# A change to a kernel

A Trainium2 kernel in Tile for eight cores. Each change is traced through the code before it is run; then its result is given, and at the end why.

## The inputs

From the reference program:

~~~python
D_MODEL = 1024
BATCH = 1
SEQ = 1024
DEPTH = 4
N_MIXERS = 3
BLOCK_Q = 128
EPS = 1e-6
GLA_HEADS = 4
GLA_KEY_DIM = D_MODEL // 2
GLA_VAL_DIM = D_MODEL
GLA_DK = GLA_KEY_DIM // GLA_HEADS
GLA_DV = GLA_VAL_DIM // GLA_HEADS
GLA_GATE_RANK = 16
GLA_GATE_NORMALIZER = 16.0
GLA_CHUNK = 64
GLA_IN = 2 * GLA_KEY_DIM + 2 * GLA_VAL_DIM + GLA_GATE_RANK
MLA_HEADS = 16
MLA_Q_RANK = 256
MLA_KV_RANK = 128
MLA_NOPE = 128
MLA_ROPE = 64
MLA_V = 128
MLA_WIDTH = MLA_HEADS * MLA_V
MLA_IN = MLA_Q_RANK + MLA_KV_RANK + MLA_ROPE + MLA_WIDTH
ROPE_THETA = 10000.0
SB_HEADS = 16
SB_HEAD_DIM = 64
SB_WIDTH = SB_HEADS * SB_HEAD_DIM
SB_IN = 4 * SB_WIDTH
N_GLA_LAYERS = (DEPTH + 2) // 3
N_MLA_LAYERS = (DEPTH + 1) // 3
N_SB_LAYERS = DEPTH // 3
kernel_name = "interleaved_gla_mla_stickbreaking_trunk"
_drawn_inputs = setup_float32
def setup_float32(seed: int = 0) -> dict:
    key = jax.random.key(0)
    ks = jax.random.split(key, 20)
    def w(k, shape, fan_in):
        return jax.random.normal(k, shape, jnp.float32) * (fan_in ** -0.5)
    def gain(k, shape):
        return 1.0 + 0.01 * jax.random.normal(k, shape, jnp.float32)
    nA, nB, nC = N_GLA_LAYERS, N_MLA_LAYERS, N_SB_LAYERS
    return {
        "x": jax.random.normal(ks[0], (BATCH, SEQ, D_MODEL), jnp.float32),
        "norm_g": gain(ks[1], (DEPTH, D_MODEL)),
        "final_g": gain(ks[2], (D_MODEL,)),
        "gla_w_in": w(ks[3], (nA, D_MODEL, GLA_IN), D_MODEL),
        "gla_w_gate2": w(ks[4], (nA, GLA_GATE_RANK, GLA_KEY_DIM), GLA_GATE_RANK),
        "gla_b_gate": 0.1 * jax.random.normal(ks[5], (nA, GLA_KEY_DIM), jnp.float32),
        "gla_norm_g": gain(ks[6], (nA, GLA_DV)),
        "gla_w_out": w(ks[7], (nA, GLA_VAL_DIM, D_MODEL), GLA_VAL_DIM),
        "mla_w_in": w(ks[8], (nB, D_MODEL, MLA_IN), D_MODEL),
        "mla_q_norm_g": gain(ks[9], (nB, MLA_Q_RANK)),
        "mla_kv_norm_g": gain(ks[10], (nB, MLA_KV_RANK)),
        "mla_w_uq": w(ks[11], (nB, MLA_Q_RANK, MLA_HEADS * (MLA_NOPE + MLA_ROPE)), MLA_Q_RANK),
        "mla_w_ukv": w(ks[12], (nB, MLA_KV_RANK, MLA_HEADS * (MLA_NOPE + MLA_V)), MLA_KV_RANK),
        "mla_w_out": w(ks[13], (nB, MLA_WIDTH, D_MODEL), MLA_WIDTH),
        "sb_w_in": w(ks[14], (nC, D_MODEL, SB_IN), D_MODEL),
        "sb_w_out": w(ks[15], (nC, SB_WIDTH, D_MODEL), SB_WIDTH),
    }
def setup_float32(seed=0):
    import zlib
    import numpy as np
    out = dict(_drawn_inputs(seed))
    spreads = {}
    factors = {'norm_g': 2.99,
     'final_g': 5.568,
     'gla_norm_g': 6.571,
     'mla_q_norm_g': 8.0,
     'mla_kv_norm_g': 8.0}
    for name, (base, spread) in spreads.items():
        noise = np.random.default_rng([zlib.crc32(name.encode()), seed]).standard_normal(out[name].shape)
        drawn = base * np.exp(spread * noise) if base else spread * noise
        out[name] = __import__('jax').numpy.asarray(drawn.astype(out[name].dtype))
    for name, factor in factors.items():
        out[name] = (out[name] * factor).astype(out[name].dtype)
    return out
def setup_inputs():
    return {k: jnp.asarray(v).astype(jnp.bfloat16) for k, v in setup_float32(0).items()}
~~~

## The kernel

This version passes the check below.

~~~python
import contextlib
import numpy as np
import ml_dtypes
import concourse.bass as bass
from concourse import mybir
DT = mybir.dt.bfloat16
H = mybir.dt.float16
F32 = mybir.dt.float32
AF = mybir.ActivationFunctionType
ALU = mybir.AluOpType
AX = mybir.AxisListType
G8 = [list(range(8))]
MESH = ("core_a", "core_b", "hbm")
EPS = 1e-6
NEG = -1e30
def input_shard_spec():
    return {
        "x": (None, MESH, None),
        "mla_w_uq": (None, None, MESH),
        "mla_w_ukv": (None, None, MESH),
    }
def _bf(a):
    return np.ascontiguousarray(a).astype(ml_dtypes.bfloat16)
def _consts():
    i = np.arange(128)
    s, t = i[:, None], i[None, :]
    ident = np.eye(128)
    mid = np.where(t < 64, 31, 95)
    m1 = -((s <= t).astype(np.float64) - (s <= mid)) / 16.0
    sv = i[:, None]
    m2 = -np.concatenate(
        [sv <= 31, sv <= 95, sv > 31, sv > 95, (sv > 31) & (sv <= 63), (sv > 63) & (sv <= 95), sv >= 0, sv < 0], axis=1
    ).astype(np.float64) / 16.0
    cm = (s <= t).astype(np.float64)
    mla_neg = np.where(t > s, NEG, 0.0)
    sb_neg = np.where(t <= s, NEG, 0.0)
    ntri = np.where(s >= t, -1.0, 0.0)
    nones = -np.ones((128, 128))
    mend = -(s > t).astype(np.float64) / 16.0
    packed = np.concatenate([ident, 0.5 * ident, m1, cm, mla_neg, sb_neg, ntri, nones, mend, m2], axis=1)
    pos = np.arange(1024, dtype=np.float64)
    inv = 10000.0 ** (-np.arange(0, 64, 2, dtype=np.float64) / 64)
    ang = pos[:, None] * inv[None, :]
    c, sn = np.cos(ang), np.sin(ang)
    c64 = np.concatenate([c, c], axis=1)
    s64 = np.concatenate([-sn, sn], axis=1)
    tab_tok = np.concatenate([c64, s64], axis=1)
    tab_t = 192.0 ** -0.5 * np.concatenate([np.tile(c64.T, (2, 1)), np.tile(s64.T, (2, 1))], axis=1)
    id16 = np.concatenate([ident, 0.5 * ident, 512.0 * ident, 8.0 * ident], axis=1)
    return _bf(packed), tab_tok.astype(np.float16), tab_t.astype(np.float16), id16.astype(np.float16)
class K:
    pass
def kernel(tc, ins, outs):
    nc = tc.nc
    with (
        tc.sbuf_pool(name="wts", bufs=1) as wp,
        tc.sbuf_pool(name="act", bufs=1) as ap,
        tc.sbuf_pool(name="work", bufs=2) as kp,
    ):
        ET = mybir.EngineType
        with tc.manual_schedule(engines={ET.PE, ET.Activation, ET.DVE, ET.Pool}):
            _build(tc, nc, ins, outs[0], wp, ap, kp)
def _build(tc, nc, ins, out, wp, ap, kp):
    packed, tab_tok, tab_t, id16 = _consts()
    d_id16 = nc.inline_tensor(id16, name="c_id16")
    d_pack = nc.inline_tensor(packed, name="c_pack")
    d_tok = nc.inline_tensor(tab_tok, name="c_tok")
    d_tabt = nc.inline_tensor(tab_t, name="c_tabt")
    pid = nc.sync.partition_id()
    cur = K()
    @contextlib.contextmanager
    def banks(n1, n2, ns=0):
        with tc.psum_pool(name="ps", bufs=1, reuse_waits="tile") as pp:
            cur.pp, cur.n1, cur.n2, cur.ns = pp, n1, n2, ns
            yield
    def b1(shape, dt=F32):
        return cur.pp.tile(shape, dt, name="b1", tag="b1", bufs=cur.n1)
    def bs(shape, dt=F32):
        return cur.pp.tile(shape, dt, name="bs", tag="bs", bufs=cur.ns)
    def b2(shape, dt=F32):
        return cur.pp.tile(shape, dt, name="b2", tag="b2", bufs=cur.n2)
    x = ap.tile([128, 1024], F32, name="x")
    dummy = ap.tile([128, 1], F32, name="dummy")
    dumo = ap.tile([128, 1], F32, name="dumo")
    nc.vector.memset(dummy[:], 0.0)
    def preload(func):
        nc.scalar.activation(dumo[:], dummy[:], func)
    preload(AF.Softplus)
    xb = kp.tile([128, 1024], DT, name="xb", tag="h", bufs=1)
    nc.sync.dma_start(out=xb[:], in_=ins["x"][0])
    cst = wp.tile([128, 1160], DT, name="cst")
    cst16 = wp.tile([128, 512], H, name="cst16")
    ident, _, m1, cm, mla_neg, sb_neg, ntri, nones, mend = (cst[:, 128 * i:128 * i + 128] for i in range(9))
    m2 = cst[:, 1152:1160]
    ident16, hident, xident, oident = (cst16[:, 128 * i:128 * i + 128] for i in range(4))
    inflight = []
    cfg = K()
    cfg.depth = 4
    def wload(out, in_):
        i = nc.sync.dma_start(out=out, in_=in_)
        if len(inflight) >= cfg.depth:
            tc.add_manual_dep(i.ins, inflight[-cfg.depth].ins.name,
                              mybir.DependencyInfo(mybir.DependencyClass.Sync, mybir.DependencyReason.DATA),
                              reason="bounded loads in flight")
        inflight.append(i)
        return i
    def bcast_row(src, n, name):
        t = wp.tile([128, n], DT, name=name)
        nc.sync.dma_start(out=t[:], in_=src.to_broadcast([128, n]))
        return t
    gB = [None] * 5
    def load_gain(i):
        src = ins["norm_g"][i:i + 1, :] if i < 4 else ins["final_g"][:].unsqueeze(0)
        t = wp.tile([128, 1024], DT, name="gain", tag="gain", bufs=2)
        (nc.sync.dma_start if i == 0 else wload)(out=t[:], in_=src.to_broadcast([128, 1024]))
        gB[i] = t
    def s2(i, shape, dt=DT):
        return kp.tile(shape, dt, name=f"s2_{i}", tag=f"s2_{i}", bufs=1)
    load_gain(0)
    nc.sync.dma_start(out=cst16[:], in_=d_id16[:, :])
    def load_gla(j, w):
        win = ins["gla_w_in"][j].rearrange("(k p) n -> p k n", p=128)
        w.a = wp.tile([128, 8, 16], DT, name="gla_a", tag="gla_a")
        small = nc.sync
        small.dma_start(out=w.a[:], in_=win[:, :, 3072:3088])
        w.g2 = wp.tile([17, 512], DT, name="gla_g2", tag="gla_g2")
        small.dma_start(out=w.g2[0:16], in_=ins["gla_w_gate2"][j])
        small.dma_start(out=w.g2[16:17], in_=ins["gla_b_gate"][j:j + 1, :])
        w.gn = wp.tile([128, 256], DT, name="gla_gn", tag="gla_gn")
        w.part = [None] * 4
        for i, lo, n in ((1, 512, 512), (2, 1024, 1024), (0, 0, 512), (3, 2048, 1024)):
            t = wp.tile([128, 8, n], DT, name=f"gla_w{i}", tag=f"gla_w{i}")
            st = 1024 // n
            for k in range(0, 8, st):
                wload(out=t[:, k:k + st], in_=win[:, k:k + st, lo:lo + n])
            w.part[i] = t
            if i == 1 and j == 0 or i == 3 and j == 1:
                if j == 0:
                    wload(out=cst[:], in_=d_pack[:, :])
                nc.sync.dma_start(out=w.gn[:], in_=ins["gla_norm_g"][j:j + 1, :].to_broadcast([128, 256]))
    def load_gla_out(w, j, tag_out):
        w.out = wp.tile([128, 8, 1024], DT, name="gla_out", tag=tag_out)
        wo = ins["gla_w_out"][j].rearrange("(k p) n -> p k n", p=128)
        for k in range(8):
            wload(out=w.out[:, k], in_=wo[:, k])
    def load_mla():
        w = K()
        win = ins["mla_w_in"][0].rearrange("(k p) n -> p k n", p=128)
        w.lat = wp.tile([128, 8, 512], DT, name="mla_lat", tag="mla_lat")
        for k in range(0, 8, 2):
            wload(out=w.lat[:, k:k + 2, 0:448], in_=win[:, k:k + 2, 0:448])
        w.uq = wp.tile([128, 2, 384], DT, name="mla_uq")
        wload(out=w.uq[:], in_=ins["mla_w_uq"][0].rearrange("(k p) n -> p k n", p=128))
        w.ukv = wp.tile([128, 512], DT, name="mla_ukv")
        nc.sync.dma_start(out=w.ukv[:], in_=ins["mla_w_ukv"][0])
        w.gq = bcast_row(ins["mla_q_norm_g"][0:1, :], 256, "gq")
        w.gkv = bcast_row(ins["mla_kv_norm_g"][0:1, :], 128, "gkv")
        w.tok = wp.tile([128, 128], H, name="tabtok")
        nc.sync.dma_start(out=w.tok[:], in_=d_tok[bass.ds(pid * 128, 128), :])
        w.tab = wp.tile([128, 2048], H, name="tabt")
        wload(out=w.tab[:], in_=d_tabt[:, :])
        w.g = []
        for i in range(2):
            t = wp.tile([128, 8, 1024], DT, name=f"mla_g{i}", tag=f"slotC{i}")
            for c in range(0, 1024, 512):
                for k in range(0, 8, 2):
                    wload(out=t[:, k:k + 2, c:c + 512],
                          in_=win[:, k:k + 2, 448 + 1024 * i + c:960 + 1024 * i + c])
            w.g.append(t)
        w.out = []
        wo = ins["mla_w_out"][0].rearrange("(k p) n -> p k n", p=128)
        for i in range(8):
            t = wp.tile([128, 2, 1024], DT, name=f"mla_out{i}", tag=f"slotD{i}")
            for k in range(2):
                wload(out=t[:, k], in_=wo[:, 2 * i + k])
            w.out.append(t)
        return w
    def mla_swaps(w):
        nc.gpsimd.tensor_copy(w.lat[:, :, 448:480], w.lat[:, :, 416:448])
        nc.gpsimd.tensor_copy(w.lat[:, :, 480:512], w.lat[:, :, 384:416])
        w.qr = wp.tile([128, 2, 128], DT, name="mla_qr")
        w.qs = wp.tile([128, 2, 128], DT, name="mla_qs")
        for h in range(2):
            o = 192 * h + 128
            nc.gpsimd.tensor_copy(w.qr[:, :, 64 * h:64 * h + 64], w.uq[:, :, o:o + 64])
            nc.gpsimd.tensor_copy(w.qs[:, :, 64 * h:64 * h + 32], w.uq[:, :, o + 32:o + 64])
            nc.gpsimd.tensor_copy(w.qs[:, :, 64 * h + 32:64 * h + 64], w.uq[:, :, o:o + 32])
    sbw = ins["sb_w_in"][0].rearrange("(k p) n -> p k n", p=128)
    def load_sb_qkv(w):
        def cols(dst, lo, n):
            st = 1024 // n
            for k in range(0, 8, st):
                wload(out=dst[:, k:k + st], in_=sbw[:, k:k + st, lo:lo + n])
        w.k = wp.tile([128, 8, 1024], DT, name="sb_k", tag="gla_w2")
        cols(w.k, 1024, 1024)
        w.q = wp.tile([128, 8, 1024], DT, name="sb_q", tag="gla_w3")
        cols(w.q, 0, 1024)
        w.v = []
        for i in range(2):
            w.v.append(wp.tile([128, 8, 512], DT, name=f"sb_v{i}", tag=f"gla_w{i}"))
            cols(w.v[i], 2048 + 512 * i, 512)
    def load_sb_g(w):
        w.g = wp.tile([128, 8, 1024], DT, name="sb_g", tag="slotC0")
        for k in range(8):
            wload(out=w.g[:, k], in_=sbw[:, k, 3072:4096])
    def load_sb_out(w):
        w.out = wp.tile([128, 8, 1024], DT, name="sb_out", tag="slotB")
        wo = ins["sb_w_out"][0].rearrange("(k p) n -> p k n", p=128)
        for k in range(8):
            wload(out=w.out[:, k], in_=wo[:, k])
    wg0 = K()
    load_gla(0, wg0)
    load_gla_out(wg0, 0, "slotB")
    cfg.depth = 3
    load_gain(1)
    wm = load_mla()
    ws = K()
    nhalf = ap.tile([128, 4], F32, name="nhalf")
    nc.vector.memset(nhalf[:], -0.5)
    SPL = [(0, 512), (512, 256), (768, 256)]
    def rstd_of(ssq, n, width):
        ms = kp.tile([128, n], F32, name="ms", tag="ms", bufs=4)
        nc.vector.tensor_scalar(ms[:], ssq, 1.0 / width, EPS, op0=ALU.mult, op1=ALU.add)
        r = kp.tile([128, n], F32, name="rstd", tag="rstd", bufs=4)
        nc.gpsimd.tensor_tensor(out=r[:], in0=ms[:], in1=nhalf[:, 0:n], op=ALU.pow)
        return r
    class Norm:
        def __init__(self, gb):
            self.gb = gb
            self.ssq = kp.tile([128, 3], F32, name="ssq", tag="ssq")
            self.xg = kp.tile([128, 1024], H, name="xg", tag="xg", bufs=1)
            self.junk = kp.tile([128, 512], DT, name="junk", tag="junk", bufs=1)
            self.part = kp.tile([128, 1], F32, name="part", tag="part")
        def piece(self, i, add):
            o, n = SPL[i]
            sl = slice(o, o + n)
            if add is not None:
                nc.vector.tensor_tensor(out=x[:, sl], in0=x[:, sl], in1=add, op=ALU.add)
                src = x[:, sl]
            else:
                src = xb[:, sl]
            nc.scalar.activation(self.junk[:, 0:n], src, AF.Square, accum_out=self.ssq[:, i:i + 1])
            if i == 2:
                nc.vector.scalar_tensor_tensor(out=self.part[:], in0=self.ssq[:, 0:1], scalar=1024.0 * EPS,
                                               in1=self.ssq[:, 1:2], op0=ALU.add, op1=ALU.add)
            nc.vector.scalar_tensor_tensor(out=self.xg[:, sl], in0=src, scalar=0.0625, in1=self.gb[:, sl],
                                           op0=ALU.mult, op1=ALU.mult)
        def rstd(self):
            ms = kp.tile([128, 1], F32, name="ms", tag="ms", bufs=4)
            nc.vector.tensor_tensor(out=ms[:], in0=self.ssq[:, 2:3], in1=self.part[:], op=ALU.add)
            r = kp.tile([128, 1], F32, name="rstd", tag="rstd", bufs=4)
            nc.gpsimd.tensor_tensor(out=r[:], in0=ms[:], in1=nhalf[:, 0:1], op=ALU.pow)
            return r
        def hT(self):
            r = self.rstd()
            dg = kp.tile([128, 128], H, name="ndg", tag="dg", bufs=4)
            nc.vector.tensor_scalar(dg[:], xident, r[:], None, op0=ALU.mult)
            hT = kp.tile([128, 8, 128], H, name="hT", tag="hT")
            for c in range(0, 8, 4):
                pt = b1([128, 4, 128])
                for i in range(4):
                    nc.tensor.matmul(pt[:, i], self.xg[:, 128 * (c + i):128 * (c + i) + 128], dg[:],
                                     start=True, stop=True)
                if c == 0:
                    nc.vector.tensor_copy(hT[:, c:c + 4], pt[:])
                else:
                    nc.scalar.copy(hT[:, c:c + 4], pt[:])
            return hT
    def transpose_to(dst, src, n):
        for c in range(0, n, 4):
            m = min(4, n - c)
            pt = b1([128, m, 128], H)
            for i in range(m):
                nc.tensor.transpose(pt[:, i], src[:, 128 * (c + i):128 * (c + i) + 128], ident16)
            if c % 8 == 0:
                nc.vector.tensor_copy(dst[:, c:c + m], pt[:])
            else:
                nc.scalar.copy(dst[:, c:c + m], pt[:])
    def out_proj(lhs, w, groups, gb):
        po = [b1([128, 512]) for _ in range(3)]
        last = groups[-1][-1]
        first = groups[0][0]
        nm = Norm(gb)
        for ks in groups:
            for i, (o, n) in enumerate(SPL):
                for k in ks:
                    nc.tensor.matmul(po[i][:, 0:n], lhs(k), w(k)[:, o:o + n], start=k == first, stop=k == last)
        for i, (o, n) in enumerate(SPL):
            nm.piece(i, po[i][:, 0:n])
        return nm
    def gla(nm, w, gb, hook=None):
        alT = kp.tile([17, 128], H, name="alT", tag="alT", bufs=1)
        at = s2(14, [128, 4, 128], H)
        snd2 = s2(8, [128, 8, 128], H)
        nc.gpsimd.memset(alT[:], 1.0)
        nc.gpsimd.memset(at[64:128, :, 0:64], 0.0)
        nc.gpsimd.memset(snd2[:, 0], 0.0)
        hT = nm.hT()
        pa = b1([16, 128])
        for k in range(8):
            nc.tensor.matmul(pa[:], w.a[:, k], hT[:, k], start=k == 0, stop=k == 7)
        nc.vector.tensor_copy(alT[0:16], pa[:])
        pk = b1([128, 512])
        for k in range(2):
            nc.tensor.matmul(pk[:], hT[:, k], w.part[1][:, k], start=k == 0, stop=False)
        pz = b1([128, 512])
        nc.tensor.matmul(pz[:], alT[:], w.g2[:], start=True, stop=True)
        sp = s2(10, [128, 512], H)
        nc.scalar.activation(sp[:], pz[:], AF.Softplus, scale=-1.0)
        for k in range(2, 8):
            nc.tensor.matmul(pk[:], hT[:, k], w.part[1][:, k], start=False, stop=k == 7)
        pv = [b1([128, 512]) for _ in range(2)]
        v = s2(3, [128, 1024], H)
        def vproj(c):
            for k in range(8):
                nc.tensor.matmul(pv[c][:], hT[:, k], w.part[2][:, k, 512 * c:512 * c + 512],
                                 start=k == 0, stop=k == 7)
            nc.scalar.copy(v[:, 512 * c:512 * c + 512], pv[c][:])
        pd = b1([128, 512])
        for k in range(4):
            nc.tensor.matmul(pv[0][:], hT[:, k], w.part[2][:, k, 0:512], start=k == 0, stop=False)
        nc.tensor.matmul(pd[:], mend, sp[:], start=True, stop=True)
        paux = b1([128, 4, 8])
        for h in range(4):
            nc.tensor.matmul(paux[:, h], sp[:, 128 * h:128 * h + 128], m2, start=True, stop=True)
        for k in range(4, 8):
            nc.tensor.matmul(pv[0][:], hT[:, k], w.part[2][:, k, 0:512], start=False, stop=k == 7)
        ed = s2(1, [128, 512], F32)
        nc.scalar.activation(ed[:], pd[:], AF.Exp)
        eaux = kp.tile([128, 4, 8], F32, name="eaux", tag="eaux", bufs=1)
        nc.scalar.activation(eaux[:], paux[:], AF.Exp)
        kdec = s2(11, [128, 512], H)
        nc.vector.tensor_tensor(out=kdec[:], in0=pk[:], in1=ed[:], op=ALU.mult)
        nc.scalar.copy(v[:, 0:512], pv[0][:])
        snd = s2(6, [128, 8, 65], F32)
        rcv = s2(7, [128, 8, 65], F32)
        sndb, rcvb = snd.bitcast(H), rcv.bitcast(H)
        nc.vector.tensor_copy(
            snd[:, :, 64:65].rearrange("p (h e) o -> p h e o", e=2),
            eaux[:, :, 6:7].unsqueeze(2).to_broadcast([128, 4, 2, 1]))
        vproj(1)
        pkv = [b1([128, 2, 256]) for _ in range(2)]
        for h in range(4):
            nc.tensor.matmul(pkv[h // 2][:, h % 2], kdec[:, 128 * h:128 * h + 128], v[:, 256 * h:256 * h + 256],
                             start=True, stop=True)
        nc.vector.tensor_copy(sndb[:, 0:4, 0:128], pkv[0][:].rearrange("p h (e c) -> p (h e) c", e=2))
        nc.scalar.copy(sndb[:, 4:8, 0:128], pkv[1][:].rearrange("p h (e c) -> p (h e) c", e=2))
        with tc.collective(replica_groups=G8, shared_outs=[rcv[:]], sems=1) as cc:
            n = cc.remote_dma_broadcast_einops(rcv[:], snd[:], remote_sem=cc.sems[0], rearrange="R p S c -> S p R c")
            cc.wait_inc(cc.sems[0], n, acquire=[rcv[:]])
        pc = b1([128, 4, 128])
        for h in range(4):
            nc.tensor.matmul(pc[:, h], sp[:, 128 * h:128 * h + 128], m1, start=True, stop=True)
        cq = s2(0, [128, 4, 128], F32)
        nc.vector.tensor_scalar(cq[:], pc[:], 42.0, -42.0, op0=ALU.min, op1=ALU.max)
        em = s2(1, [128, 4, 128], F32)
        ep = s2(2, [128, 4, 128], F32)
        nc.scalar.activation(em[:], cq[:], AF.Exp, scale=-1.0)
        nc.scalar.activation(ep[:], cq[:], AF.Exp)
        pkT, pqT = b1([128, 4, 128]), b1([128, 4, 128])
        for i, p in ((1, pkT), (0, pqT)):
            for h in range(4):
                for k in range(8):
                    nc.tensor.matmul(p[:, h], w.part[i][:, k, 128 * h:128 * h + 128], hT[:, k],
                                     start=k == 0, stop=k == 7)
        kf = s2(16, [128, 4, 128], F32)
        nc.vector.tensor_tensor(out=kf[:], in0=pkT[:], in1=em[:], op=ALU.mult)
        khi = s2(0, [128, 2, 4, 128])
        klo = s2(17, [128, 2, 4, 128])
        nc.scalar.copy(khi[:, 0], kf[:])
        nc.gpsimd.tensor_tensor(out=klo[:, 0], in0=kf[:], in1=khi[:, 0], op=ALU.subtract)
        kx = s2(12, [128, 2, 4, 64], H)
        nc.vector.tensor_tensor(out=kx[:, 0], in0=kf[:, :, 0:64],
                                in1=eaux[:, :, 4:5].to_broadcast([128, 4, 64]), op=ALU.mult)
        sin = s2(9, [128, 8, 128], H)
        nc.vector.tensor_copy(snd2[:, 1], rcvb[:, 0, 0:128])
        for r in range(2, 8):
            for e in range(2):
                sl = slice(64 * e, 64 * e + 64)
                nc.vector.scalar_tensor_tensor(out=snd2[:, r, sl], in0=snd2[:, r - 1, sl],
                                               scalar=rcv[:, r - 1, 64:65], in1=rcvb[:, r - 1, sl],
                                               op0=ALU.mult, op1=ALU.add)
        with tc.collective(replica_groups=G8, shared_outs=[sin[:]], sems=1) as cc:
            n = cc.remote_dma_broadcast_einops(sin[:], snd2[:], remote_sem=cc.sems[0], rearrange="R p S c -> S p R c")
            cc.wait_inc(cc.sems[0], n, acquire=[sin[:]])
        qf = s2(1, [128, 4, 128], F32)
        nc.vector.scalar_tensor_tensor(out=qf[:], in0=pqT[:], scalar=128.0 ** -0.5, in1=ep[:],
                                       op0=ALU.mult, op1=ALU.mult)
        nc.scalar.copy(khi[:, 1], qf[:])
        nc.vector.tensor_tensor(out=klo[:, 1], in0=qf[:], in1=khi[:, 1], op=ALU.subtract)
        nc.gpsimd.tensor_tensor(out=kx[:, 1], in0=qf[:, :, 64:128],
                                in1=eaux[:, :, 5:6].to_broadcast([128, 4, 64]), op=ALU.mult)
        qt = s2(15, [128, 4, 128], H)
        nc.gpsimd.tensor_tensor(out=qt[:].rearrange("p h (e t) -> p h e t", e=2),
                                in0=qf[:].rearrange("p h (e t) -> p h e t", e=2),
                                in1=eaux[:, :, 0:2].unsqueeze(3).to_broadcast([128, 4, 2, 64]), op=ALU.mult)
        sgT = s2(4, [128, 8, 128], H)
        def gate(c):
            pg = b1([128, 4, 128])
            for i in range(4):
                m = c + i
                for k in range(8):
                    nc.tensor.matmul(pg[:, i], w.part[3][:, k, 128 * m:128 * m + 128], hT[:, k],
                                     start=k == 0, stop=k == 7)
            th = s2(5, [128, 4, 128], H) if c == 0 else s2(11, [128, 4, 128], H)
            nc.scalar.activation(th[:], pg[:], AF.Tanh, scale=0.5)
            return th, pg
        def gate_end(c, tp):
            nc.vector.scalar_tensor_tensor(out=sgT[:, c:c + 4], in0=tp[0][:], scalar=1.0, in1=tp[1][:],
                                           op0=ALU.add, op1=ALU.mult)
        g0 = gate(0)
        pat = b1([128, 4, 128])
        for h in range(4):
            for e in range(2):
                sl = slice(64 * e, 64 * e + 64)
                trip = [(khi, khi), (klo, khi), (khi, klo)]
                for i, (ka, qa) in enumerate(trip):
                    nc.tensor.matmul(pat[sl, h, sl], ka[:, 0, h, sl], qa[:, 1, h, sl], start=i == 0, stop=i == 2)
        for h in range(4):
            nc.tensor.matmul(pat[0:64, h, 64:128], kx[:, 0, h], kx[:, 1, h], start=True, stop=True)
        nc.scalar.copy(at[0:64, :, 64:128], pat[0:64, :, 64:128])
        for e in range(2):
            sl = slice(64 * e, 64 * e + 64)
            nc.vector.tensor_tensor(out=at[sl, :, sl], in0=pat[sl, :, sl],
                                    in1=cm[sl, sl].unsqueeze(1).to_broadcast([64, 4, 64]), op=ALU.mult)
        po = [b1([128, 2, 256]) for _ in range(2)]
        for h in range(4):
            p = po[h // 2][:, h % 2]
            nc.tensor.matmul(p, at[:, h], v[:, 256 * h:256 * h + 256], start=True, stop=False)
            nc.tensor.matmul(p, qt[:, h], sin[:, 2 * h:2 * h + 2].rearrange("p a b -> p (a b)"),
                             start=False, stop=True)
        gssq = kp.tile([128, 4], F32, name="gssq", tag="gssq")
        junk = kp.tile([128, 256], DT, name="gjunk", tag="gjunk", bufs=1)
        og = s2(2, [128, 1024], H)
        ogT = kp.tile([128, 8, 128], H, name="ogT", tag="hT")
        rs = []
        gate_end(0, g0)
        for b in range(2):
            for h in (2 * b, 2 * b + 1):
                nc.scalar.activation(junk[:], po[b][:, h % 2], AF.Square, accum_out=gssq[:, h:h + 1])
            nc.vector.scalar_tensor_tensor(out=og[:, 512 * b:512 * b + 512].rearrange("p (a c) -> p a c", a=2),
                                           in0=po[b][:], scalar=0.0625,
                                           in1=w.gn[:].unsqueeze(1).to_broadcast([128, 2, 256]),
                                           op0=ALU.mult, op1=ALU.mult)
            rs.append(rstd_of(gssq[:, 2 * b:2 * b + 2], 2, 256.0))
        dgs = []
        for h in range(4):
            dg = kp.tile([128, 128], H, name="odg", tag="dg", bufs=4)
            nc.vector.tensor_scalar(dg[:], oident, rs[h // 2][:, h % 2:h % 2 + 1], None, op0=ALU.mult)
            dgs.append(dg)
        g4 = gate(4)
        if hook:
            hook()
        pts = [b1([128, 4, 128]) for _ in range(2)]
        for k in range(8):
            nc.tensor.matmul(pts[k // 4][:, k % 4], og[:, 128 * k:128 * k + 128], dgs[k // 2][:], start=True, stop=True)
        for b in range(2):
            if b == 1:
                gate_end(4, g4)
            nc.vector.tensor_tensor(out=ogT[:, 4 * b:4 * b + 4], in0=pts[b][:], in1=sgT[:, 4 * b:4 * b + 4], op=ALU.mult)
        return out_proj(lambda k: ogT[:, k], lambda k: w.out[:, k], [list(range(8))], gb)
    def gate_T(hT, wgt, c, dst):
        pg = b1([128, 4, 128])
        for i in range(4):
            for k in range(8):
                nc.tensor.matmul(pg[:, i], wgt[:, k, 128 * (c + i):128 * (c + i) + 128], hT[:, k],
                                 start=k == 0, stop=k == 7)
        th = s2(11 + (c // 4) % 2, [128, 4, 128], H)
        nc.scalar.activation(th[:], pg[:], AF.Tanh, scale=0.5)
        def end():
            nc.vector.scalar_tensor_tensor(out=dst, in0=th[:], scalar=1.0, in1=pg[:], op0=ALU.add, op1=ALU.mult)
        return end
    def mla(nm, w):
        hT = nm.hT()
        latT = wp.tile([128, 4, 8, 128], H, name="latT", tag="slotB")
        lat = kp.tile([128, 512], H, name="lat", tag="s2_7", bufs=1)
        lsnd = kp.tile([128, 4, 128], H, name="lsnd", tag="s2_8", bufs=1)
        plA, plB = b1([128, 256]), b1([128, 256])
        for p, o in ((plA, 256), (plB, 0)):
            for k in range(8):
                nc.tensor.matmul(p[:], hT[:, k], w.lat[:, k, o:o + 256], start=k == 0, stop=k == 7)
        junk = kp.tile([128, 256], DT, name="gjunk", tag="gjunk", bufs=1)
        t1 = kp.tile([128, 64], F32, name="t1", tag="t1", bufs=1)
        t2 = kp.tile([128, 64], F32, name="t2", tag="t2", bufs=1)
        ssq = kp.tile([128, 2], F32, name="lssq", tag="lssq")
        nc.scalar.activation(junk[:, 0:128], plA[:, 0:128], AF.Square, accum_out=ssq[:, 1:2])
        nc.scalar.activation(junk[:], plB[:], AF.Square, accum_out=ssq[:, 0:1])
        nc.vector.tensor_tensor(out=t1[:], in0=plA[:, 128:192], in1=w.tok[:, 0:64], op=ALU.mult)
        rA = rstd_of(ssq[:, 1:2], 1, 128.0)
        nc.vector.tensor_tensor(out=t2[:], in0=plA[:, 192:256], in1=w.tok[:, 64:128], op=ALU.mult)
        for i in range(2):
            nc.vector.tensor_tensor(out=lat[:, 384 + 64 * i:448 + 64 * i], in0=t1[:], in1=t2[:], op=ALU.add)
        rB = rstd_of(ssq[:, 0:1], 1, 256.0)
        nc.vector.scalar_tensor_tensor(out=lat[:, 256:384], in0=plA[:, 0:128], scalar=rA[:], in1=w.gkv[:],
                                       op0=ALU.mult, op1=ALU.mult)
        nc.vector.scalar_tensor_tensor(out=lat[:, 0:256], in0=plB[:], scalar=rB[:], in1=w.gq[:],
                                       op0=ALU.mult, op1=ALU.mult)
        sgT = [s2(15 + i, [128, 8, 128], H) for i in range(2)]
        g0 = gate_T(hT, w.g[0], 0, sgT[0][:, 0:4])
        for a in (1, 0):
            pt = b2([128, 2, 128], H)
            for i in range(2):
                o = 256 * a + 128 * i
                nc.tensor.transpose(pt[:, i], lat[:, o:o + 128], ident16)
            if a:
                nc.scalar.copy(lsnd[:, 2:4], pt[:])
            else:
                nc.vector.tensor_copy(lsnd[:, 0:2], pt[:])
        with tc.collective(replica_groups=G8, shared_outs=[latT[:]], sems=2) as cc:
            for i in (1, 0):
                n = cc.remote_dma_broadcast_einops(latT[:, 2 * i:2 * i + 2], lsnd[:, 2 * i:2 * i + 2],
                                                   remote_sem=cc.sems[i], repeat="R p k t -> S p k R t")
            for i in (1, 0):
                cc.wait_inc(cc.sems[i], n, acquire=[latT[:, 2 * i:2 * i + 2]])
        g0()
        gate_T(hT, w.g[0], 4, sgT[0][:, 4:8])()
        lt = latT[:].rearrange("p k r t -> p k (r t)")
        qn = [s2(h, [128, 1024], H) for h in range(2)]
        kn = [s2(2 + h, [128, 1024], H) for h in range(2)]
        qr = [s2(4, [128, 1024], H), s2(17, [128, 1024], H)]
        nc.gpsimd.memset(qr[0][64:128], 0.0)
        nc.gpsimd.memset(qr[1][0:64], 0.0)
        vv = [s2(13 + i, [128, 4, 256], H) for i in range(2)]
        wv = w.ukv[:].rearrange("p (h x) -> p h x", h=2)[:, :, 128:256]
        def kproj(h):
            p = b2([128, 1024])
            for c in range(2):
                nc.tensor.matmul(p[:, 512 * c:512 * c + 512], w.ukv[:, 256 * h:256 * h + 128],
                                 lt[:, 2, 512 * c:512 * c + 512], start=True, stop=True)
            nc.scalar.copy(kn[h][:], p[:])
        def vproj(c):
            p = b2([128, 4, 256])
            for i in range(4):
                nc.tensor.matmul(p[:, i].rearrange("p (h x) -> p h x", h=2),
                                 lt[:, 2, 512 * c + 128 * i:512 * c + 128 * i + 128], wv, start=True, stop=True)
            nc.vector.tensor_copy(vv[c][:], p[:])
        def qproj(h):
            p = b2([128, 1024])
            for c in range(2):
                for k in range(2):
                    nc.tensor.matmul(p[:, 512 * c:512 * c + 512], w.uq[:, k, 192 * h:192 * h + 128],
                                     lt[:, k, 512 * c:512 * c + 512], start=k == 0, stop=k == 1)
            nc.scalar.mul(qn[h][:], p[:], 192.0 ** -0.5)
        def qrope(c):
            sl = slice(512 * c, 512 * c + 512)
            ta = s2(5, [128, 512], H)
            tb = s2(6, [128, 512], H)
            for dst, wt, off in ((ta, w.qr, 0), (tb, w.qs, 1024)):
                p = b1([128, 512])
                for k in range(2):
                    nc.tensor.matmul(p[:], wt[:, k], lt[:, k, sl], start=k == 0, stop=k == 1)
                nc.vector.tensor_tensor(out=dst[:], in0=p[:], in1=w.tab[:, off + 512 * c:off + 512 * c + 512], op=ALU.mult)
            for h in range(2):
                hs = slice(64 * h, 64 * h + 64)
                nc.vector.tensor_tensor(out=qr[h][hs, sl], in0=ta[hs], in1=tb[hs], op=ALU.add)
        kproj(0)
        vproj(1)
        kproj(1)
        vproj(0)
        load_sb_g(ws)
        qrope(1)
        qproj(0)
        qrope(0)
        rec, osnds = [], []
        for h in range(2):
            osnds.append(s2(9 + 2 * h, [128, 8, 128], H))
            rec.append(s2(10 + 2 * h, [128, 8, 128], H))
        units = [(h, i) for h in range(2) for i in (7, 3, 6, 2, 5, 1, 4, 0)]
        NU = len(units)
        st = [K() for _ in units]
        def scores(u):
            h, i = units[u]
            nk = 128 * (i + 1)
            qs = slice(128 * i, 128 * i + 128)
            ps = st[u].ps = b2([128, 1024]) if i > 3 else bs([128, 512])
            for c in range(0, nk, 512):
                e = min(nk, c + 512)
                nc.tensor.matmul(ps[:, c:e], qn[h][:, qs], kn[h][:, c:e], start=True, stop=False)
                nc.tensor.matmul(ps[:, c:e], qr[h][:, qs], lt[:, 3, c:e], start=False, stop=e != nk)
            nc.tensor.matmul(ps[:, nk - 128:nk], ident, mla_neg, start=False, stop=True)
        def rowmax(u):
            nk = 128 * (units[u][1] + 1)
            st[u].nb = kp.tile([128, 1], F32, name="nb", tag="nb", bufs=4)
            nc.vector.tensor_reduce(st[u].nb[:], st[u].ps[:, 0:nk], axis=AX.X, op=ALU.max, negate=True)
        def expu(u):
            i = units[u][1]
            nk = 128 * (i + 1)
            st[u].pe = s2(5 + u % 2, [128, 1024], H)
            ls = st[u].ls = kp.tile([128, 1], F32, name="ls", tag="ls", bufs=4)
            nc.scalar.activation(st[u].pe[:, 0:nk], st[u].ps[:, 0:nk], AF.Exp, bias=st[u].nb[:], accum_out=ls[:])
        def diag(u):
            rc = kp.tile([128, 1], F32, name="rc", tag="rc", bufs=4)
            nc.vector.reciprocal(rc[:], st[u].ls[:])
            st[u].dg = kp.tile([128, 128], H, name="dg", tag="dg", bufs=4)
            nc.vector.tensor_scalar(st[u].dg[:], hident, rc[:], None, op0=ALU.mult)
        def ptrans(u):
            i = units[u][1]
            st[u].pt = []
            for c in range(0, i + 1, 4):
                m = min(4, i + 1 - c)
                p = b1([128, 4, 128])
                for jj in range(m):
                    nc.tensor.matmul(p[:, jj], st[u].pe[:, 128 * (c + jj):128 * (c + jj) + 128], st[u].dg[:],
                                     start=True, stop=True)
                st[u].pt.append((c, m, p))
            st[u].ptt = s2(7 + u % 2, [128, 8, 128], H)
            for c, m, p in st[u].pt:
                if c == 0:
                    nc.scalar.copy(st[u].ptt[:, c:c + m], p[:, 0:m])
                else:
                    nc.vector.tensor_copy(st[u].ptt[:, c:c + m], p[:, 0:m])
        def pv(u):
            h, i = units[u]
            pot = b1([128, 128])
            for j in range(i + 1):
                nc.tensor.matmul(pot[:], vv[j // 4][:, j % 4, 128 * h:128 * h + 128], st[u].ptt[:, j],
                                 start=j == 0, stop=j == i)
            if i >= 4:
                nc.scalar.copy(osnds[h][:, i], pot[:])
            else:
                nc.vector.tensor_copy(osnds[h][:, i], pot[:])
            if i == 0:
                with tc.collective(replica_groups=G8, shared_outs=[rec[h][:]], sems=1) as cc:
                    n = cc.remote_dma_broadcast_einops(rec[h][:], osnds[h][:], remote_sem=cc.sems[0],
                                                       rearrange="R p S t -> S p R t")
                    cc.wait_inc(cc.sems[0], n, acquire=[rec[h][:]])
        def gated(h):
            for i in range(2):
                nc.vector.tensor_tensor(out=rec[h][:, 4 * i:4 * i + 4], in0=rec[h][:, 4 * i:4 * i + 4],
                                        in1=sgT[i][:].rearrange("p (r h) t -> p r h t", h=2)[:, :, h], op=ALU.mult)
        def gate_1(m):
            pg = b1([128, 128])
            for k in range(8):
                nc.tensor.matmul(pg[:], w.g[1][:, k, 128 * m:128 * m + 128], hT[:, k], start=k == 0, stop=k == 7)
            th = kp.tile([128, 128], H, name="th1", tag="th1")
            def end():
                nc.scalar.activation(th[:], pg[:], AF.Tanh, scale=0.5)
                nc.vector.scalar_tensor_tensor(out=sgT[1][:, m], in0=th[:], scalar=1.0, in1=pg[:],
                                               op0=ALU.add, op1=ALU.mult)
            return end
        for u in range(2):
            scores(u)
            rowmax(u)
        qproj(1)
        for u in range(NU + 2):
            big = u % 2 == 0
            if u < NU:
                expu(u)
            if big and u + 2 < NU:
                scores(u + 2)
            if u < NU:
                diag(u)
            if big and u + 2 < NU:
                rowmax(u + 2)
            if 0 <= u - 1 < NU:
                ptrans(u - 1)
            if not big and u < NU:
                g_end = gate_1(u // 2)
            if 0 <= u - 2 < NU:
                pv(u - 2)
            if not big and u + 2 < NU:
                scores(u + 2)
                rowmax(u + 2)
            if not big and u < NU:
                g_end()
        gated(0)
        return rec, gated
    def mla_out(w, rec, gated, gb):
        load_sb_out(ws)
        load_gla_out(wg1, 1, "slotC1")
        gated(1)
        ks = [2 * r + h for h in range(2) for r in range(8)]
        return out_proj(lambda k: rec[k % 2][:, k // 2], lambda k: w.out[k // 2][:, k % 2], [ks[:8], ks[8:]], gb)
    def sbk(nm, w, gb):
        hT = nm.hT()
        rk, rq, rv = s2(3, [128, 8, 128], H), s2(2, [128, 8, 128], H), s2(13, [128, 8, 128], H)
        def exchange(dst, src):
            with tc.collective(replica_groups=G8, shared_outs=[dst[:]], sems=1) as cc:
                n = cc.remote_dma_broadcast_einops(dst[:], src[:], remote_sem=cc.sems[0], rearrange="R p S t -> S p R t")
                cc.wait_inc(cc.sems[0], n, acquire=[dst[:]])
        for dst, wt, tag, scale in ((rk, w.k, 4, 1.0), (rq, w.q, 14, 0.125)):
            snd = s2(tag, [128, 8, 128], H)
            for c in (0, 4):
                p = b1([128, 4, 128])
                for i in range(4):
                    for k in range(8):
                        nc.tensor.matmul(p[:, i], wt[:, k, 128 * (c + i):128 * (c + i) + 128], hT[:, k],
                                         start=k == 0, stop=k == 7)
                if c == 0:
                    nc.scalar.mul(snd[:, c:c + 4], p[:], scale)
                else:
                    nc.vector.tensor_scalar(snd[:, c:c + 4], p[:], scale, None, op0=ALU.mult)
            exchange(dst, snd)
        snd = s2(16, [128, 8, 128], H)
        for c in range(2):
            p = b1([128, 512])
            for k in range(8):
                nc.tensor.matmul(p[:], hT[:, k], w.v[c][:, k], start=k == 0, stop=k == 7)
            if c == 0:
                nc.scalar.copy(snd[:, 0:4], p[:].rearrange("p (a b) -> p a b", a=4))
            else:
                nc.vector.tensor_copy(snd[:, 4:8], p[:].rearrange("p (a b) -> p a b", a=4))
        exchange(rv, snd)
        load_gla(1, wg1)
        kT, qT = rk[:].rearrange("p r t -> p (r t)"), rq[:].rearrange("p r t -> p (r t)")
        vv = rv
        sgT = s2(15, [128, 8, 128], H)
        preload(AF.Softplus)
        sps = [[None] * 8 for _ in range(2)]
        acc = [[None] * 8 for _ in range(2)]
        for h in range(2):
            groups = [(0, 1), (2, 3, 4), (5, 6, 7)]
            for gi, g in enumerate(groups):
                n = sum(1024 - 128 * j for j in g)
                t = wp.tile([128, n], H, name=f"sp{h}{gi}", tag=f"slotD{4 + 2 * h + gi}") if gi < 2 else s2(h, [128, n], H)
                o = 0
                for j in g:
                    sps[h][j] = t[:, o:o + 1024 - 128 * j]
                    o += 1024 - 128 * j
            for gi, g in enumerate([(0, 1), (2, 3, 4, 5, 6)]):
                n = sum(896 - 128 * j for j in g)
                t = wp.tile([128, n], H, name=f"acc{h}{gi}", tag=f"slotD{2 * h + gi}")
                o = 0
                for j in g:
                    acc[h][j] = t[:, o:o + 896 - 128 * j]
                    o += 896 - 128 * j
        def chunks(j):
            lo = 128 * j
            return [(lo, 512), (512, 1024)] if lo < 512 else [(lo, 1024)]
        def scores(j, c, e, stop):
            pss = [b1([128, 512]) for _ in range(2)]
            diag = c == 128 * j
            for h in range(2):
                hs = slice(64 * h, 64 * h + 64)
                nc.tensor.matmul(pss[h][:, 0:e - c], kT[hs, 128 * j:128 * j + 128], qT[hs, c:e],
                                 start=True, stop=stop and not diag)
            if diag:
                for h in range(2):
                    nc.tensor.matmul(pss[h][:, 0:128], ident, sb_neg, start=False, stop=stop)
            return pss
        for j in range(7, -1, -1):
            lo = 128 * j
            for c, e in chunks(j):
                pss = scores(j, c, e, True)
                for h in range(2):
                    nc.scalar.activation(sps[h][j][:, c - lo:e - lo], pss[h][:, 0:e - c], AF.Softplus)
            if j < 7:
                for h in range(2):
                    nc.gpsimd.tensor_copy(acc[h][j][:, 0:128], sps[h][j + 1][:, 0:128])
                    if j < 6:
                        nc.vector.tensor_tensor(out=acc[h][j][:, 128:], in0=sps[h][j + 1][:, 128:],
                                                in1=acc[h][j + 1], op=ALU.add)
        gate_T(hT, w.g, 0, sgT[:, 0:4])()
        pot = b2([128, 1024])
        pairs = [(j, c, e) for j in range(8) for c, e in chunks(j)]
        def full_scores(j, c, e):
            lo = 128 * j
            pss = scores(j, c, e, False)
            accl = max(c, lo + 128)
            has = j < 7 and accl < e
            for h in range(2):
                nc.tensor.matmul(pss[h][:, 0:e - c], ntri, sps[h][j][:, c - lo:e - lo], start=False, stop=not has)
            if has:
                for h in range(2):
                    nc.tensor.matmul(pss[h][:, accl - c:e - c], nones, acc[h][j][:, accl - lo - 128:e - lo - 128],
                                     start=False, stop=True)
            return pss
        AHEAD = 2
        queue = [full_scores(*p) for p in pairs[:AHEAD]]
        for u, (j, c, e) in enumerate(pairs):
            pss = queue.pop(0)
            aT = [s2(5 + 2 * h + u % 2, [128, 512], H) for h in range(2)]
            for h in range(2):
                nc.scalar.activation(aT[h][:, 0:e - c], pss[h][:, 0:e - c], AF.Exp)
            if u + AHEAD < len(pairs):
                queue.append(full_scores(*pairs[u + AHEAD]))
            for h in range(2):
                nc.tensor.matmul(pot[64 * h:64 * h + 64, c:e], vv[:, j, 64 * h:64 * h + 64], aT[h][:, 0:e - c],
                                 start=j == 0, stop=j == (3 if e == 512 else 7))
        osnd = s2(9, [128, 8, 128], H)
        orcv = s2(10, [128, 8, 128], H)
        for c in range(2):
            nc.vector.tensor_scalar(osnd[:, 4 * c:4 * c + 4],
                                    pot[:, 512 * c:512 * c + 512].rearrange("p (a b) -> p a b", a=4),
                                    0.5, None, op0=ALU.mult)
        with tc.collective(replica_groups=G8, shared_outs=[orcv[:]], sems=1) as cc:
            n = cc.remote_dma_broadcast_einops(orcv[:], osnd[:], remote_sem=cc.sems[0], rearrange="R p S t -> S p R t")
            cc.wait_inc(cc.sems[0], n, acquire=[orcv[:]])
        gate_T(hT, w.g, 4, sgT[:, 4:8])()
        ogT = kp.tile([128, 8, 128], H, name="sogT", tag="hT")
        for c in (0, 4):
            nc.vector.tensor_tensor(out=ogT[:, c:c + 4], in0=orcv[:, c:c + 4], in1=sgT[:, c:c + 4], op=ALU.mult)
        return out_proj(lambda k: ogT[:, k], lambda k: w.out[:, k], [list(range(8))], gb)
    nm = Norm(gB[0])
    for i in range(3):
        nm.piece(i, None)
    nc.gpsimd.tensor_copy(x[:], xb[:])
    with banks(8, 0):
        load_gain(2)
        nm = gla(nm, wg0, gB[1], lambda: mla_swaps(wm))
    load_gain(3)
    load_sb_qkv(ws)
    wg1 = K()
    with banks(3, 2, 1):
        rec, gated = mla(nm, wm)
    with banks(8, 0):
        nm = mla_out(wm, rec, gated, gB[2])
    load_gain(4)
    with banks(6, 1):
        nm = sbk(nm, ws, gB[3])
    preload(AF.Softplus)
    with banks(8, 0):
        nm = gla(nm, wg1, gB[4])
    r = nm.rstd()
    y = kp.tile([128, 1024], DT, name="y", tag="h", bufs=1)
    nc.vector.tensor_scalar(y[:], nm.xg[:], r[:], 512.0, op0=ALU.mult, op1=ALU.mult)
    ya = [wp.tile([128, 8, 256], DT, name=f"ya{i}", tag=f"slotD{i}") for i in range(4)]
    with tc.collective(replica_groups=G8, shared_outs=[t[:] for t in ya], sems=4) as cc:
        for i in range(4):
            n = cc.remote_dma_broadcast_einops(ya[i][:], y[:, 256 * i:256 * i + 256], remote_sem=cc.sems[i],
                                               repeat="R p c -> S p R c")
        for i in range(4):
            cc.wait_inc(cc.sems[i], n, acquire=[ya[i][:]])
    for i in range(4):
        nc.sync.dma_start(out=out[0].rearrange("(r p) c -> p r c", p=128)[:, :, 256 * i:256 * i + 256], in_=ya[i][:])
~~~

## The check

Each version is built for the chip and then run in the instruction-level simulator with its race detector on. The run must end, and the outputs must be finite and agree with the reference within bounds. A version can fail by a data race, a semaphore race, a deadlock, NaN or inf, wrong values, a read of memory that it has not written, or a refusal by the build. The simulator fills memory that was never written with NaN and refuses most reads of bytes that still belong to an earlier tile. Tile gives a tile its slot at its first write; tiles of one tag take their slots in the order in which the code first writes them, while other ready work may be reordered; a deadlock over slots is found when the kernel is built.

## Change 1, to the kernel above

~~~diff
--- before.py
+++ after.py
@@ -3,6 +3,8 @@
 import ml_dtypes
 import concourse.bass as bass
 from concourse import mybir
+from concourse.libnrt import PhysicalAddress, get_dma_mask_from_physical
+from concourse.replica_groups import logical_to_physical_core_id
 DT = mybir.dt.bfloat16
 H = mybir.dt.float16
 F32 = mybir.dt.float32
@@ -814,12 +816,18 @@
     r = nm.rstd()
     y = kp.tile([128, 1024], DT, name="y", tag="h", bufs=1)
     nc.vector.tensor_scalar(y[:], nm.xg[:], r[:], 512.0, op0=ALU.mult, op1=ALU.mult)
-    ya = [wp.tile([128, 8, 256], DT, name=f"ya{i}", tag=f"slotD{i}") for i in range(4)]
-    with tc.collective(replica_groups=G8, shared_outs=[t[:] for t in ya], sems=4) as cc:
-        for i in range(4):
-            n = cc.remote_dma_broadcast_einops(ya[i][:], y[:, 256 * i:256 * i + 256], remote_sem=cc.sems[i],
-                                               repeat="R p c -> S p R c")
-        for i in range(4):
-            cc.wait_inc(cc.sems[i], n, acquire=[ya[i][:]])
+    ya = wp.tile([128, 8, 1024], DT, name="ya", tag="slotC0")
+    with tc.collective(replica_groups=G8, shared_outs=[ya[:]], sems=1) as cc:
+        for arm in tc.SwitchCoreId([mybir.EngineType.Pool], n=512):
+            rank = arm.logical % 8
+            chip = arm.logical - rank
+            phys = [logical_to_physical_core_id(chip + r, arm.node_id_4) for r in range(8)]
+            masks = [get_dma_mask_from_physical(p, phys[0]) for p in phys]
+            to = PhysicalAddress.from_phys(phys[0], node_id=arm.node_id_4)
+            cc.remote_dma(ya[:, rank], y[:], remote_sem=cc.sems[0], pid=to.pnc, routing_id=to.rid,
+                          dma_engine_mask=masks[rank])
+            if rank == 0:
+                cc.wait_inc(cc.sems[0], sum(bin(m).count("1") for m in masks), acquire=[ya[:]])
     for i in range(4):
-        nc.sync.dma_start(out=out[0].rearrange("(r p) c -> p r c", p=128)[:, :, 256 * i:256 * i + 256], in_=ya[i][:])
+        nc.sync.dma_start(out=out[0, 256 * i:256 * i + 256].rearrange("(r p) c -> p r c", p=128),
+                          in_=ya[:, 2 * i:2 * i + 2])
~~~

### Trace

1. The diff, hunk by hunk.
 - Imports: `PhysicalAddress`, `get_dma_mask_from_physical`, `logical_to_physical_core_id`. No buffer is touched.
 - Destination: four `ya{i}` tiles [128, 8, 256] on `slotD0..3` become one `ya` [128, 8, 1024] DT on `slotC0`.
 - Collective: four broadcasts to all cores, with `sems=4` and four waits on every core, become one `cc.remote_dma` per core inside `tc.SwitchCoreId([Pool], n=512)`. It uses `sems=1`, and the wait sits under `if rank == 0`.
 - Output: four `dma_start` calls that split columns become four that split rows, reading `ya[:, 2 * i:2 * i + 2]`.

2. Imports. Each imported name is used in the arm: `logical_to_physical_core_id` for `phys`, `get_dma_mask_from_physical` for `masks`, `PhysicalAddress.from_phys` for `to`. Their bodies are left out, so their return values cannot be checked here.

3. Slot size and earlier owners of `slotC0`. Per partition, `ya` takes 8·1024·2 = 16384 bytes. `mla_g0` has the same shape and dtype, and so has `sb_g`. Their first writes come in the order mla_g0, sb_g, ya, and the tag does not grow. The last reader of `sb_g` is `gate_T(hT, w.g, 4, sgT[:, 4:8])()` in `sbk`, and the whole second `gla` lies between it and `ya`. The second GLA's output weights are on `slotC1`, a different tag. No slot cycle appears.

4. Could a sender write core 0's `slotC0` while core 0 still reads `sb_g`? `shared_outs=[ya[:]]` declares the destination to the collective on every core, as earlier exchanges do, so the readiness handshake covers that tile. The write into core 0 therefore follows the release of `sb_g` there. Every core runs the same program, so the tile has the same address on all of them.

5. Shapes of the transfer. For rank 0, `ya[:, 0]` is [128, 1024] and `y[:]` is [128, 1024]. Rank 3 uses `ya[:, 3]`, and rank 7 uses `ya[:, 7]`, the last block. Source and destination are both bf16 in SBUF, 2048 bytes per partition. The eight writes are disjoint and cover all 16384 bytes of `ya`. Every one of them is addressed to `phys[0]`, as `pid=to.pnc, routing_id=to.rid` shows.

6. Does each arm select the right core? For logical 0, rank = 0 and chip = 0. For logical 5, rank = 5, chip = 0, and `phys[0]` is logical 0. For logical 511, rank = 7 and chip = 504, so the destination is logical 504. The eight cores of one group thus agree on one destination, and no arm addresses any other rank.

7. The semaphore count on core 0. The wait value is the sum of set bits over eight masks, and each sender r passes `masks[r]`, computed from the same `phys` list. The Trainium skill's DMA page says that a DMA's semaphore counts the engines that finish, each posting after its own data. If an engine of the mask posts one increment, the wait is met exactly when all eight transfers have landed. The builder's accounting for `remote_dma` is not printed. One semaphore carries all eight streams, but the wait is for the full sum and no intermediate threshold is used, so no early pass arises.

8. Ordering of `y` before the send. `y` is written by `nc.vector.tensor_scalar(y[:], nm.xg[:], r[:], ...)`, and the remote DMA takes `y[:]` as its tracked source. Nothing rewrites tag "h" afterwards. On the source side this closes.

9. The output's row mapping. For i = 0, rows 0..255 split as r = 2, p = 128, against `ya[:, 0:2]`, which is [128, 2, 1024]. For i = 1, rows 256..511 meet ranks 2 and 3. For i = 3, rows 768..1023 meet `ya[:, 6:8]`. Input `x` is sharded over the sequence by `MESH`, so rank r owns rows 128r..128r+127. On core 0 the rows land correctly, and both sides are legal for a DMA between SBUF and DRAM.

10. Who writes `ya` on cores 1 to 7 before the output read? The removed block put a broadcast into each core's own `ya[i]` and a wait on each core: `cc.wait_inc(cc.sems[i], n, acquire=[ya[i][:]])`. The new block sends only to `phys[0]`, so no write reaches `ya` on core 1, core 4 or core 7. The four `nc.sync.dma_start(out=..., in_=ya[:, 2 * i:2 * i + 2])` calls stand outside the switch and have no rank condition. On core 4 they read all 16384 bytes per partition of `slotC0`.

11. What do those bytes hold on core 4? The last local write into the slot was `wload(out=w.g[:, k], in_=sbw[:, k, 3072:4096])`, the data of `sb_g`. The new tile's only declared writer is the collective, whose acquire runs only in rank 0's arm. The read on cores 1 to 7 is therefore of bytes left from the earlier tile, or of a reset slot. The check names a read of memory that the version has not written, and the simulator refuses most reads of bytes still belonging to an earlier tile.

12. Could that read be harmless because only core 0's output counts? No printed line says which core's output is compared. The gather to one core is consistent with such a reading. Even then the seven reads still execute in the simulator, where the refusal applies to the read itself and not to the comparison. If the read were let through, the outputs of cores 1 to 7 would hold gate weights in place of the result.

13. A hang on cores 1 to 7? They have no wait on `cc.sems[0]` and no one increments theirs, so nothing stalls there. Core 0 receives from all eight ranks, its own included.

14. Weighing. Core 0's path holds: shapes, slot and count agree as far as the lines show. On cores 1 to 7 the unconditional output loads read a tile that nothing wrote there, on every schedule. That is met before any comparison of values. The remaining doubt is whether the collective's declaration of `ya` satisfies the simulator on those cores and whether only core 0's output is compared. The forecast is a refused read of another tile's bytes.

Verdict before the run: it reads memory that it has not written, or goes out of bounds (chance of passing: 37 in 100).

### Result

The version read memory that it had not written, or went out of bounds.

~~~text
concourse.bass_interp.WorkerFailure: Worker process crashed during simulation: 3 (exit code 1), 4 (exit code 1), 6 (exit code 1), 7 (exit code 1), 8 (exit code 1)
Worker 3 raised RuntimeError: Attempt to read data for sbuf tensor ya_2654 (id: 349) accessed memory that's potentially conflicting with
- sb_g_868 (line 205, id: 122)
(The other workers' errors are in this exception's `raised`, and on stderr.)
~~~

## Why change 1 failed

Another version passed the same check. Against the failing version:

~~~diff
--- before.py
+++ after.py
@@ -828,6 +828,7 @@
                           dma_engine_mask=masks[rank])
             if rank == 0:
                 cc.wait_inc(cc.sems[0], sum(bin(m).count("1") for m in masks), acquire=[ya[:]])
-    for i in range(4):
+    with tc.If(pid == 0):
+      for i in range(4):
         nc.sync.dma_start(out=out[0, 256 * i:256 * i + 256].rearrange("(r p) c -> p r c", p=128),
                           in_=ya[:, 2 * i:2 * i + 2])
~~~

The collective pushes only to one core. Each arm sends `y[:]` to `pid=to.pnc, routing_id=to.rid`, and `to` is built from `phys[0]`, so rank 0's `ya` receives eight blocks and ranks 1 to 7 receive none. The removed code had broadcast slices of `y` into each `ya[i]` on all eight cores.

The four output `dma_start` calls stand after the switch on every core. `wait_inc` executes nothing; reads after the join wait for the largest count over the arms, and the join pads the other arms up to it. On ranks 1 to 7 that count is therefore met without any data, and the DMAs read `ya` in `slotC0`. The bytes there are still those that `wload(out=w.g[:, k], ...)` wrote for `sb_g`, and the message names this pair, `ya_2654` and `sb_g_868`. The deciding rule, that the simulator refuses most reads of bytes that still belong to an earlier tile, comes from the check and the message.

The repair puts the loop under `with tc.If(pid == 0):`. Only the core that received the data now reads `ya`, which removes the faulty reads and not just the report.

On a chip nothing would refuse the read: ranks 1 to 7 would store `sb_g` weights in `out` (not run). Rank 0's rows are unaffected. Whether the other outputs matter is not printed, though the passing version leaves them unwritten.

The trace in hindsight. Steps 10 and 11 decided it: no send reaches ranks 1 to 7, yet the output loop reads `ya` there, over `sb_g`. The message names that tile.

Step 13 is false in "They have no wait on `cc.sems[0]` and no one increments theirs": their output reads wait for the largest count over the arms, which the join pads, so they proceed without data. Step 11 is false in "whose acquire runs only in rank 0's arm": `wait_inc` runs nothing, and its count binds readers after the join on every core.

Step 7's count rested on unprinted accounting of `remote_dma`; the passing version keeps those lines. Step 12's doubt about the read being harmless is settled for the simulator, which refuses it. The passing run also shows that outputs left unwritten on ranks 1 to 7 are accepted.

To carry over. When an exchange to all cores becomes a gather to one, check that every later read of the destination is limited to the receiving core, since a count padded at the join lets the other cores read without data.
